# Residual addition after each normalised branch shared between the Vector engine and GpSimd, with its semaphores and addend buffers

A Trainium2 kernel in raw Bass, reviewed for correctness before it was run.

## The reference

~~~python
import jax, jax.numpy as jnp
from jax import lax
import numpy as np
D_MODEL = 1024
BATCH = 1
SEQ = 512
DEPTH = 2
GRID_W = 64
CTX_LEN = 256
N_BRANCH = 3
MIX_W = 512
HEAD_DIM = 64
N_HEADS = MIX_W // HEAD_DIM
CONV_WIDTH = 3
D_DECAY_LORA = 64
D_AAA_LORA = 64
D_GATE_LORA = 128
NA_ROWS = 8
NA_COLS = 16
D_FF = -(-(8 * D_MODEL) // (3 * 256)) * 256
ROPE_THETA = 10000.0
EPS = 1e-6
LN_X_EPS = 64e-5
NEG_INF = -1e30
C_CONV = 3 * MIX_W
C_RWKV = 3 * MIX_W + D_DECAY_LORA + D_AAA_LORA
C_ATTN = 3 * MIX_W
C_GATE = N_BRANCH * D_MODEL
D_IN = C_CONV + C_RWKV + D_GATE_LORA + C_ATTN + C_GATE
IN_SPLITS = [C_CONV, C_CONV + C_RWKV, C_CONV + C_RWKV + D_GATE_LORA, C_CONV + C_RWKV + D_GATE_LORA + C_ATTN]
RWKV_SPLITS = [MIX_W, 2 * MIX_W, 3 * MIX_W, 3 * MIX_W + D_DECAY_LORA]
kernel_name = 'hybrid_conv_rwkv7_natten_dit'
def rms_norm(x, g):
    xf = x.astype(jnp.float32)
    y = xf * lax.rsqrt(jnp.mean(xf * xf, axis=-1, keepdims=True) + EPS)
    return (y * g.astype(jnp.float32)).astype(x.dtype)
def heads(t):
    return t.reshape(t.shape[:-1] + (N_HEADS, HEAD_DIM))
def shift_seq(z, offset):
    if offset == 1:
        return jnp.pad(z[:, :-1], ((0, 0), (1, 0), (0, 0)))
    return jnp.pad(z[:, 1:], ((0, 0), (0, 1), (0, 0)))
def short_conv_mixer(u, conv_w):
    b_gate, c_gate, h = jnp.split(u, 3, axis=-1)
    z = c_gate * h
    zc = conv_w[0] * shift_seq(z, 1) + conv_w[1] * z + conv_w[2] * shift_seq(z, -1)
    return b_gate * zc
def rwkv_scan_inputs(z, mu, w0, w2, a0, a2, k_k, k_a):
    f32 = jnp.float32
    per_dir = []
    for d, offset in enumerate((1, -1)):
        zd = z + mu[d] * (shift_seq(z, offset) - z)
        r, k, v, lw, la = jnp.split(zd, RWKV_SPLITS, axis=-1)
        w_log = -jax.nn.softplus(-(w0[d] + jnp.tanh(lw) @ w2[d])) - 0.5
        decay = jnp.exp(-jnp.exp(w_log.astype(f32)))
        a = jax.nn.sigmoid(a0[d] + la @ a2[d])
        kk = heads(k * k_k).astype(f32)
        kk = kk * lax.rsqrt(jnp.maximum(jnp.sum(kk * kk, axis=-1, keepdims=True), 1e-24))
        k = k * (1.0 + (a - 1.0) * k_a)
        seqs = [heads(t).astype(f32) for t in (r, decay, k, v)] + [-kk, kk * heads(a).astype(f32)]
        if d == 1:
            seqs = [jnp.flip(t, axis=1) for t in seqs]
        per_dir.append(seqs)
    return [jnp.stack(pair, axis=0).transpose(2, 0, 1, 3, 4) for pair in zip(*per_dir)]
def wkv_scan(state0, xs, emit):
    def step(S, inp):
        r, w, k, v, a, b = inp
        sa = jnp.einsum('dbhij,dbhj->dbhi', S, a)
        S = S * w[..., None, :] + sa[..., :, None] * b[..., None, :] + v[..., :, None] * k[..., None, :]
        y = jnp.einsum('dbhij,dbhj->dbhi', S, r) if emit else None
        return S, y
    return lax.scan(step, state0, tuple(xs))
def merge_dirs(t):
    return t[:, 0] + jnp.flip(t[:, 1], axis=0)
def rwkv_readout(ys, xs, lg, r_k, g2, lnx_g, lnx_b):
    f32 = jnp.float32
    r, k, v = xs[0], xs[2], xs[3]
    y = merge_dirs(ys)
    bonus = merge_dirs(jnp.sum(r * k * r_k.astype(f32), axis=-1, keepdims=True) * v)
    mean = jnp.mean(y, axis=-1, keepdims=True)
    var = jnp.mean(jnp.square(y - mean), axis=-1, keepdims=True)
    y = (y - mean) * lax.rsqrt(var + LN_X_EPS) * heads(lnx_g).astype(f32) + heads(lnx_b).astype(f32) + bonus
    T, B = y.shape[0], y.shape[1]
    y = y.transpose(1, 0, 2, 3).reshape(B, T, MIX_W).astype(lg.dtype)
    return y * (jax.nn.sigmoid(lg) @ g2)
def axial_rope(x, row, col):
    def rotate(xp, pos):
        half = xp.shape[-1] // 2
        freqs = ROPE_THETA ** (-jnp.arange(half, dtype=jnp.float32) / half)
        ang = pos.astype(jnp.float32)[:, None] * freqs
        cos, sin = jnp.cos(ang)[None, :, None, :], jnp.sin(ang)[None, :, None, :]
        x1, x2 = jnp.split(xp.astype(jnp.float32), 2, axis=-1)
        return jnp.concatenate([x1 * cos - x2 * sin, x1 * sin + x2 * cos], axis=-1)
    rd = HEAD_DIM // 2
    return jnp.concatenate([rotate(x[..., :rd], row), rotate(x[..., rd:], col)], axis=-1).astype(x.dtype)
def neighbourhood_attention(q, k, v, k_ctx, v_ctx, rpb):
    f32 = jnp.float32
    B, T = q.shape[0], q.shape[1]
    rows = T // GRID_W
    kh = min(NA_ROWS, rows)
    band = kh * GRID_W
    scale = HEAD_DIM ** -0.5
    t = jnp.arange(T)
    q_rot = axial_rope(q, t // GRID_W, t % GRID_W).transpose(0, 2, 1, 3)
    k_rot = axial_rope(k, t // GRID_W, t % GRID_W).transpose(0, 2, 1, 3)
    q_pl = q.transpose(0, 2, 1, 3)
    v_l = v.transpose(0, 2, 1, 3)
    kc = k_ctx.transpose(0, 2, 1, 3)
    vc = v_ctx.transpose(0, 2, 1, 3)
    key_col = jnp.arange(band) % GRID_W
    q_col = jnp.arange(GRID_W)
    col_start = jnp.clip(q_col - NA_COLS // 2, 0, GRID_W - NA_COLS)
    in_win = (key_col[None, :] >= col_start[:, None]) & (key_col[None, :] < col_start[:, None] + NA_COLS)
    dc = jnp.clip(key_col[None, :] - q_col[:, None] + NA_COLS - 1, 0, 2 * NA_COLS - 2)
    def row_block(i):
        row_start = jnp.clip(i - kh // 2, 0, rows - kh)
        qi = lax.dynamic_slice_in_dim(q_rot, i * GRID_W, GRID_W, axis=2)
        qpi = lax.dynamic_slice_in_dim(q_pl, i * GRID_W, GRID_W, axis=2)
        kb = lax.dynamic_slice_in_dim(k_rot, row_start * GRID_W, band, axis=2)
        vb = lax.dynamic_slice_in_dim(v_l, row_start * GRID_W, band, axis=2)
        dr = jnp.broadcast_to(row_start + jnp.arange(band) // GRID_W - i + NA_ROWS - 1, (GRID_W, band))
        bias = rpb[:, dr, dc].astype(f32)
        s_lat = jnp.einsum('bhqd,bhkd->bhqk', qi, kb).astype(f32) * scale + bias
        s_lat = jnp.where(in_win, s_lat, NEG_INF)
        s_ctx = jnp.einsum('bhqd,bhkd->bhqk', qpi, kc).astype(f32) * scale
        p = jax.nn.softmax(jnp.concatenate([s_lat, s_ctx], axis=-1), axis=-1).astype(v.dtype)
        return (jnp.einsum('bhqk,bhkd->bhqd', p[..., :band], vb)
                + jnp.einsum('bhqk,bhkd->bhqd', p[..., band:], vc))
    out = lax.map(row_block, jnp.arange(rows))
    return out.transpose(1, 0, 3, 2, 4).reshape(B, T, MIX_W)
def context_attention(q, k, v):
    s = jnp.einsum('blhd,bmhd->bhlm', q, k).astype(jnp.float32) * HEAD_DIM ** -0.5
    p = jax.nn.softmax(s, axis=-1).astype(v.dtype)
    out = jnp.einsum('bhlm,bmhd->blhd', p, v)
    return out.reshape(out.shape[0], out.shape[1], MIX_W)
def merge_branches(gate_u, branches, w_up, w_o):
    gates = jax.nn.sigmoid(gate_u.reshape(gate_u.shape[:-1] + (N_BRANCH, D_MODEL)))
    proj = jnp.einsum('btnm,nmd->btnd', jnp.stack(branches, axis=-2), w_up)
    return jnp.sum(gates * proj, axis=-2) @ w_o
def swiglu(h, w_in, w_out):
    a, b = jnp.split(h @ w_in, 2, axis=-1)
    return (jax.nn.silu(a) * b) @ w_out
def token_mixing(hx, hc, w_in, conv_w, rwkv_mu, rwkv_w0, rwkv_w2, rwkv_a0, rwkv_a2, rwkv_kk, rwkv_ka,
                 rwkv_rk, rwkv_g2, lnx_g, lnx_b, na_rpb, w_up, w_o, with_ctx_out):
    conv_x, rz_x, lg_x, att_x, gate_x = jnp.split(hx @ w_in, IN_SPLITS, axis=-1)
    conv_c, rz_c, lg_c, att_c, gate_c = jnp.split(hc @ w_in, IN_SPLITS, axis=-1)
    a_x = short_conv_mixer(conv_x, conv_w)
    B = hx.shape[0]
    state0 = jnp.zeros((2, B, N_HEADS, HEAD_DIM, HEAD_DIM), jnp.float32)
    xs_c = rwkv_scan_inputs(rz_c, rwkv_mu, rwkv_w0, rwkv_w2, rwkv_a0, rwkv_a2, rwkv_kk, rwkv_ka)
    state_c, ys_c = wkv_scan(state0, xs_c, with_ctx_out)
    xs_x = rwkv_scan_inputs(rz_x, rwkv_mu, rwkv_w0, rwkv_w2, rwkv_a0, rwkv_a2, rwkv_kk, rwkv_ka)
    _, ys_x = wkv_scan(state_c, xs_x, True)
    b_x = rwkv_readout(ys_x, xs_x, lg_x, rwkv_rk, rwkv_g2, lnx_g, lnx_b)
    q_x, k_x, v_x = [heads(t) for t in jnp.split(att_x, 3, axis=-1)]
    q_c, k_c, v_c = [heads(t) for t in jnp.split(att_c, 3, axis=-1)]
    c_x = neighbourhood_attention(q_x, k_x, v_x, k_c, v_c, na_rpb)
    y_x = merge_branches(gate_x, (a_x, b_x, c_x), w_up, w_o)
    if not with_ctx_out:
        return y_x, None
    a_c = short_conv_mixer(conv_c, conv_w)
    b_c = rwkv_readout(ys_c, xs_c, lg_c, rwkv_rk, rwkv_g2, lnx_g, lnx_b)
    c_c = context_attention(q_c, k_c, v_c)
    y_c = merge_branches(gate_c, (a_c, b_c, c_c), w_up, w_o)
    return y_x, y_c
def setup_inputs(seed: int = 0) -> dict:
    key = jax.random.key(seed)
    ks = jax.random.split(key, 26)
    f32 = jnp.float32
    def nrm(k, shape, s):
        return s * jax.random.normal(k, shape, f32)
    return {
        'x': nrm(ks[0], (BATCH, SEQ, D_MODEL), 1.0),
        'c': nrm(ks[1], (BATCH, D_MODEL), 1.0),
        'ctx': nrm(ks[2], (BATCH, CTX_LEN, D_MODEL), 1.0),
        'c_ctx': nrm(ks[3], (D_MODEL,), 1.0),
        'w_ada': nrm(ks[4], (DEPTH, D_MODEL, 6 * D_MODEL), D_MODEL ** -0.5),
        'b_ada': nrm(ks[5], (DEPTH, 6 * D_MODEL), 0.01),
        'norm_g': 1.0 + nrm(ks[6], (DEPTH, 4, D_MODEL), 0.05),
        'w_in': nrm(ks[7], (DEPTH, D_MODEL, D_IN), D_MODEL ** -0.5),
        'conv_w': nrm(ks[8], (DEPTH, CONV_WIDTH, MIX_W), CONV_WIDTH ** -0.5),
        'rwkv_mu': jax.random.uniform(ks[9], (DEPTH, 2, C_RWKV), f32, 0.0, 1.0),
        'rwkv_w0': jax.random.uniform(ks[10], (DEPTH, 2, MIX_W), f32, -6.0, 0.0),
        'rwkv_w2': nrm(ks[11], (DEPTH, 2, D_DECAY_LORA, MIX_W), 0.1 * D_DECAY_LORA ** -0.5),
        'rwkv_a0': nrm(ks[12], (DEPTH, 2, MIX_W), 0.1),
        'rwkv_a2': nrm(ks[13], (DEPTH, 2, D_AAA_LORA, MIX_W), 0.5 * D_AAA_LORA ** -0.5),
        'rwkv_kk': 0.85 + nrm(ks[14], (DEPTH, MIX_W), 0.05),
        'rwkv_ka': 1.0 + nrm(ks[15], (DEPTH, MIX_W), 0.05),
        'rwkv_rk': nrm(ks[16], (DEPTH, N_HEADS, HEAD_DIM), 0.1),
        'rwkv_g2': nrm(ks[17], (DEPTH, D_GATE_LORA, MIX_W), D_GATE_LORA ** -0.5),
        'lnx_g': 1.0 + nrm(ks[18], (DEPTH, MIX_W), 0.05),
        'lnx_b': nrm(ks[19], (DEPTH, MIX_W), 0.01),
        'na_rpb': nrm(ks[20], (DEPTH, N_HEADS, 2 * NA_ROWS - 1, 2 * NA_COLS - 1), 0.1),
        'w_up': nrm(ks[21], (DEPTH, N_BRANCH, MIX_W, D_MODEL), MIX_W ** -0.5),
        'w_o': nrm(ks[22], (DEPTH, D_MODEL, D_MODEL), D_MODEL ** -0.5),
        'w_ffn_in': nrm(ks[23], (DEPTH, D_MODEL, 2 * D_FF), D_MODEL ** -0.5),
        'w_ffn_out': nrm(ks[24], (DEPTH, D_FF, D_MODEL), D_FF ** -0.5),
    }
def reference(x, c, ctx, c_ctx, w_ada, b_ada, norm_g, w_in, conv_w, rwkv_mu, rwkv_w0, rwkv_w2, rwkv_a0,
              rwkv_a2, rwkv_kk, rwkv_ka, rwkv_rk, rwkv_g2, lnx_g, lnx_b, na_rpb, w_up, w_o, w_ffn_in, w_ffn_out):
    for l in range(DEPTH):
        with_ctx_out = l < DEPTH - 1
        mod_x = (jax.nn.silu(c) @ w_ada[l] + b_ada[l])[:, None, :]
        mod_c = jax.nn.silu(c_ctx) @ w_ada[l] + b_ada[l]
        sh1, sc1, gate1, sh2, sc2, gate2 = jnp.split(mod_x, 6, axis=-1)
        csh1, csc1, cgate1, csh2, csc2, cgate2 = jnp.split(mod_c, 6, axis=-1)
        hx = rms_norm(x, norm_g[l, 0]) * (1.0 + sc1) + sh1
        hc = rms_norm(ctx, norm_g[l, 0]) * (1.0 + csc1) + csh1
        y_x, y_c = token_mixing(hx, hc, w_in[l], conv_w[l], rwkv_mu[l], rwkv_w0[l], rwkv_w2[l], rwkv_a0[l],
                                rwkv_a2[l], rwkv_kk[l], rwkv_ka[l], rwkv_rk[l], rwkv_g2[l], lnx_g[l], lnx_b[l],
                                na_rpb[l], w_up[l], w_o[l], with_ctx_out)
        x = x + gate1 * rms_norm(y_x, norm_g[l, 1])
        hx = rms_norm(x, norm_g[l, 2]) * (1.0 + sc2) + sh2
        x = x + gate2 * rms_norm(swiglu(hx, w_ffn_in[l], w_ffn_out[l]), norm_g[l, 3])
        if with_ctx_out:
            ctx = ctx + cgate1 * rms_norm(y_c, norm_g[l, 1])
            hc = rms_norm(ctx, norm_g[l, 2]) * (1.0 + csc2) + csh2
            ctx = ctx + cgate2 * rms_norm(swiglu(hc, w_ffn_in[l], w_ffn_out[l]), norm_g[l, 3])
    return x
_drawn_inputs = setup_inputs
def setup_inputs(seed=0):
    import zlib
    import numpy as np
    out = dict(_drawn_inputs(seed))
    spreads = {}
    factors = {'rwkv_w2': 8.0, 'rwkv_a0': 5.367, 'lnx_g': 6.225, 'lnx_b': 46.086, 'na_rpb': 24.054}
    for name, (base, spread) in spreads.items():
        noise = np.random.default_rng([zlib.crc32(name.encode()), seed]).standard_normal(out[name].shape)
        drawn = base * np.exp(spread * noise) if base else spread * noise
        out[name] = __import__('jax').numpy.asarray(drawn.astype(out[name].dtype))
    for name, factor in factors.items():
        out[name] = (out[name] * factor).astype(out[name].dtype)
    return out
~~~

## The kernel before

This version passed the check below.

Parts that the change does not touch are left out, as marked.

~~~python
import math
from contextlib import ExitStack
import numpy as np
import concourse.bass as bass
from concourse import mybir
D, SEQ, CTX, DEPTH, MIX, HD, FF = 1024, 512, 256, 2, 512, 64, 2816
P = 128
T = CTX + SEQ
GW, GR = 64, SEQ // 64
NROW, NCOL = 8, 16
KD, KM, NJ = D // P, MIX // P, FF // P
HP = MIX // P
CHUNK = 64
NBLK = T // P
SEGS = [(0, CTX), (CTX, T)]
DSEG = [[(0, CTX), (CTX, T)], [(SEQ, T), (0, SEQ)]]
QCOLS = 16
KCOLS = 32
KEY0 = [0, 8, 24, 32]
VCOL0 = [0, 16, 8, 24, 40, 32, 48]
VARIANT = [0, 1, 1, 2]
RPB = (2 * NROW - 1) * (2 * NCOL - 1)
RPB_PAD = 16
BX = 48
DECAY = math.exp(-0.5)
EPS, LN_EPS = 1e-6, 64e-5
V_NG, V_CW, V_MU, V_MUL, V_W0, V_A0 = 0, 32, 44, 68, 70, 78
V_KK, V_KA, V_RK, V_LG, V_LB = 86, 90, 94, 98, 102
NV = V_LB + HP
NADA = 6 * KD
# ... lines 31 to 71 left out
def program(nc, a, debug=None):
    F = mybir.dt.float32
    R = mybir.dt.float32r
    ALU = mybir.AluOpType
    ACT = mybir.ActivationFunctionType
    AX = mybir.AxisListType.X
    ctx = ExitStack()
    with ctx:
        def sb(name, n):
            return ctx.enter_context(nc.sbuf_tensor(name, [P, n], F))
        def sem(name):
            return ctx.enter_context(nc.semaphore(name))
        side_dram, gates_dram, ddx_dram = a["side_dram"], a["gates_dram"], a["ddx_dram"]
        glob = sb("glob", 4 * P)
        IDENT, MEAN_D, SAME, PERM = [glob[:, j * P:(j + 1) * P] for j in range(4)]
        vec = sb("vec", NV)
        cin = sb("cin", KD * 32)
        pick = sb("pick", 2)
        bada = sb("bada", DEPTH * NADA)
        padded = sb("mod1", NADA * 2 + 4)
        mods = [sb("mod0", NADA * 2), padded[:, 4:]]
        ders = [sb(f"der{l}", 4 * KD * 2) for l in range(DEPTH)]
        one = sb("one", 4)
        def both(name, n):
            with nc.sbuf_tensor(name, [P, n], F) as whole:
                pass
            return whole, ctx.enter_context(nc.sbuf_tensor(name + "_rounded", [P, n], R))
# ... lines 99 to 101 left out
        NA_ = 9216 + 25984
        with nc.sbuf_tensor("arena", [P, NA_], F) as arena:
            pass
        with nc.sbuf_tensor("branches_low", [P, 3 * HP * T], R) as br_lo, nc.sbuf_tensor("branches_high", [P, 3 * HP * T], R) as br_hi:
            pass
        win_hi = ctx.enter_context(nc.sbuf_tensor("branch_weights_high", [P, 3 * 8 * P], R))
        sb("arena_low", NJ * T - 3 * 8 * P)
        hx_hi, hx_lo, w_parts = [ctx.enter_context(nc.sbuf_tensor(name, [P, n], R))
                                 for name, n in (("hx_high", KD * T), ("hx_low", KD * T), ("weight_parts", 4 * 8 * P))]
        sb("arena_high", NA_ - NJ * T - 2 * KD * T - 4 * 8 * P)
        banks = ctx.enter_context(nc.psum_tensor("banks", [P, 8 * 512], F))
        bank = [banks[:, i * 512:(i + 1) * 512] for i in range(8)]
        RES = resid[:, :].rearrange("p (k t) -> p k t", k=KD)
        HX = hx[:, :].rearrange("p (k t) -> p k t", k=KD)
        CIN = cin[:, :].rearrange("p (k s) -> p k s", s=32)
        MOD = [x[:, :].rearrange("p (j s) -> p j s", s=2) for x in mods]
        DER = [x[:, :].rearrange("p (n k s) -> p n k s", n=4, s=2) for x in ders]
# ... lines 119 to 125 left out
        BR = arena[:, 0:3 * HP * T].rearrange("p (n k t) -> p n k t", n=3, k=HP)
        WS0 = 3 * HP * T
        FFN_END = NJ * T + 2 * KD * T + 4 * 8 * P
        norm_ws = Carve(FFN_END)
        NSQ = [norm_ws(T), norm_ws(T)]
        norm_ws = Carve(2 * KD * T)
        NRS = norm_ws(T)
        norm_ws = Carve(KD * T)
        NTMP, WHOLE = [[norm_ws(T) for _ in range(2)]], [[norm_ws(T) for _ in range(4)]]
        norm_ws = Carve(NJ * T + KD * T + 4 * T)
        SQUARES = [norm_ws(T) for _ in range(4)]
# ... lines 137 to 140 left out
        slab_full = [sem(f"slab_full_{s}") for s in range(4)]
        slab_used = [sem(f"slab_used_{s}") for s in range(4)]
        silu_done = sem("silu_done")
        ada_prod = Count(sem("ada_products"), 4)
        ada_copy = Count(sem("ada_copied"), 4, primed=1)
        ada_moved = Count(sem("ada_rows_in_sbuf"), 4)
        ada_cols = Count(sem("ada_columns_made"), 4)
        late_prod = Count(sem("late_ada_products"), HP, 4)
        late_copy = Count(sem("late_ada_copied"), HP, 4, primed=1)
        sq_made = Count(sem("squares_made"), 8)
        sq_used = Count(sem("squares_used"), 8)
        rs_made = sem("rms_made")
        added = Count(sem("residual_tiles_added"), KD)
        norm_whole = Count(sem("norm_tiles_whole"), KD)
        norm_high = {e: Count(sem(f"norm_tiles_rounded_{e}"), KD // 2) for e in ("act", "dve")}
        norm_rest = {e: Count(sem(f"norm_rests_{e}"), n) for e, n in (("pool", KD - 2), ("dve", 2))}
        lora_high = sem("lora_weights_rounded")
        resid_kept = [sem(f"residual_tile_{k}_in_dram") for k in range(KD)]
        resid_back = sem("residual_loaded_again")
        ap_scaled = Count(sem("norm_scaled"), KD)
        LOGEXP, SIGMOID, SILU = "natural_log_exp_and_others", "sigmoid_and_others", "silu_and_others"
        segs_of = lambda l, all_tokens=False: [0, 1] if (l == 0 or all_tokens) else [1]
        nbar = {}
        PHASES = 3
        def phase_barrier(e, name):
# ... lines 166 to 168 left out
        STREAM = []
        for l in range(DEPTH):
            if l == 0:
                STREAM.append(((l, "ada"), 4, (1, 1, 1, 1)))
# ... lines 173 to 191 left out
        def products(outs, blocks, rhs, segs, done_before=None):
            for s in segs:
                for k, w in enumerate(blocks):
                    last = nc.tensor.matmul(outs[s], w, rhs(k, s), start=(k == 0), stop=(k == len(blocks) - 1))
                    if done_before is not None:
                        last.then_inc(done_before, 1)
                        done_before = None
# ... lines 199 to 205 left out
        MIX_HI, MIX_LO = [x[:, :].rearrange("p (k t) -> p k t", k=KD) for x in (hx_r, resid_r)]
        WIN_HI = [win_hi[:, s * 8 * P:(s + 1) * 8 * P] for s in range(3)]
# ... lines 208 to 212 left out
        def hx_products(outs, slot, segs, done_before=None):
            for s in segs:
                for k in range(KD):
                    first, last = hx_product(outs[s], WIN_HI[slot], slots_r[slot], k, s)
                    if done_before is not None:
                        first.then_inc(done_before, 1)
                        done_before = None
# ... lines 220 to 222 left out
        def sync_program(sp):
            def load(l, phase, s, i, k, src, cols=8 * P):
                sp.wait_ge(slab_used[s], nth(l, phase, s, i, k) + 1)
                sp.dma_start(slots[s][:, 0:cols], src.rearrange("a p n -> p (a n)")).then_inc(slab_full[s], 16)
            def tile(name, l, j):
                return a[name][l, bass.ds(j, 1), :, :]
            for l in range(DEPTH):
                if l == 0:
                    with sp.Fori(0, 4) as i:
                        for s in range(4):
                            load(l, "ada", s, i, 0, tile("w_ada", l, i * 4 + s))
                for s in range(2):
                    load(l, "lora", s, 0, 0, a["w_lora"][l, s:s + 1, :, :])
                if l:
                    for k in range(KD):
                        sp.wait_ge(added.sem, added.ready(1, k))
                        sp.dma_start(a["resid_dram"][:, k * T:(k + 1) * T], RES[:, k, :]).then_inc(resid_kept[k], 16)
                stage_sp(sp, l, PRO, -1, 0)
                for hp in range(HP - 1):
                    stage_sp(sp, l, BODY, hp, hp + 1)
                stage_sp(sp, l, TAIL, HP - 1, HP)
                sp.wait_ge(phase_end, 4 * (PHASES * l + 1))
                load_bias(sp, l, 0)
                with sp.Fori(0, HP) as hp:
                    for k in range(2):
                        if l == 0:
                            for s in range(4):
                                load(l, "late_ada", s, hp, k, tile("w_ada", l, hp * 8 + (2 * KD + 4 * k + s)))
# ... lines 251 to 269 left out
        def each_out_slab(e, h, body, after_first=None):
            body(h, 0, 0, 0)
            if after_first is not None:
                after_first()
            with e.Fori(0, NJ // 4 - 1) as i:
# ... lines 275 to 287 left out
        def add_bias(l, j, n, ps):
            return nc.vector.tensor_tensor(MOD[l][:, bass.ds(j, n), :], ps.rearrange("p (j s) -> p j s", s=2),
                                           bada[:, bass.ds(j + l * NADA, n)].unsqueeze(2).to_broadcast([P, n, 2]), ALU.add)
        ROWS0 = arena[:, NJ * T:NJ * T + 4 * P]
        def ada_pe(pe, l):
# ... lines 293 to 314 left out
        def scales(dve, l, which):
            for n in which:
                part, is_scale = [(1, True), (2, False), (4, True), (5, False)][n]
                g = vec[:, V_NG + n * KD:V_NG + (n + 1) * KD].unsqueeze(2).to_broadcast([P, KD, 2])
                nc.vector.scalar_tensor_tensor(out=DER[l][:, n], in0=MOD[l][:, part * KD:(part + 1) * KD, :], scalar=1.0 if is_scale else 0.0,
                                               in1=g, op0=ALU.add, op1=ALU.mult)
            dve.drain()
        def square_of(use, k):
            return SQUARES[k] if use % 4 == 3 and k < 4 else NSQ[k % 2]
        def stats_bank(use):
            return pair((4, 6, 4, 0)[use % 4])
        def square(act, use, k, src, dst, reuse=True):
            if reuse and k >= 2:
                act.wait_ge(sq_used.sem, sq_used.ready(use, k - 2))
            return nc.scalar.activation(dst, src, ACT.Square)
        def rms_act(act, use, segs):
            act.wait_ge(sq_used.sem, sq_used.ready(use, KD - 1))
            for s in segs:
                nc.scalar.activation(NRS[:, SEGS[s][0]:SEGS[s][1]], stats_bank(use)[s], ACT.Ln, bias=one[:, 0:1])
            act.drain()
            lo = SEGS[segs[0]][0]
            nc.scalar.activation(NRS[:, lo:T], NRS[:, lo:T], ACT.Exp, scale=-0.5).then_inc(rs_made, 1)
        def stats_act(act, use, segs, after, between):
            lo = SEGS[segs[0]][0]
            for k in range(KD):
                if after is not None:
                    act.wait_ge(added.sem, added.ready(after, k))
                square(act, use, k, RES[:, k, lo:T], NSQ[k % 2][:, lo:T]).then_inc(sq_made.sem, 1)
                if k in (0, 3):
                    between(k // 3)
            rms_act(act, use, segs)
        def stats_pe(pe, use, segs, tiles=range(KD)):
            for k in tiles:
                pe.wait_ge(sq_made.sem, sq_made.ready(use, k))
                for s in segs:
                    last = nc.tensor.matmul(stats_bank(use)[s], MEAN_D, square_of(use, k)[:, SEGS[s][0]:SEGS[s][1]], start=(k == 0), stop=(k == KD - 1))
                last.then_inc(sq_used.sem, 1)
        def evict_and_square(act, l, half, use, k, ps, dst, segs, reuse):
            for s in segs:
                gain = ders[l][:, (half * 2 + 1) * KD * 2 + k * 2 + s:(half * 2 + 1) * KD * 2 + k * 2 + s + 1]
                nc.scalar.activation(dst[:, SEGS[s][0]:SEGS[s][1]], ps[s], ACT.Copy, scale=gain)
            for s in segs:
                last = square(act, use, k, ps[s], square_of(use, k)[:, SEGS[s][0]:SEGS[s][1]], reuse and s == segs[0])
            last.then_inc(sq_made.sem, 1)
        REST_DVE = (3, 6)
        def rest_place(k):
            e = "dve" if k in REST_DVE else "pool"
            return e, sum((x in REST_DVE) == (k in REST_DVE) for x in range(k))
        def wait_rest(engine, use, k):
            e, i = rest_place(k)
            engine.wait_ge(norm_rest[e].sem, norm_rest[e].ready(use, i))
        def wait_high(engine, use, k):
            e = norm_high["dve" if k % 2 else "act"]
            engine.wait_ge(e.sem, e.ready(use, k // 2))
        def of_norm(half):
            return (MIX_HI, MIX_LO) if half == 0 else (HX_HI, HX_LO)
        def affine(use, half, k, s):
            i = half * 2 * KD * 2 + k * 2 + s
            j = half * 3 * KD * 2 + k * 2 + s
            return ders[use // 2][:, i:i + 1], mods[use // 2][:, j:j + 1]
        def norm_rest_of(engine, e, use, half, k, lo):
            wait_high(e, use, k)
            e.wait_ge(norm_whole.sem, norm_whole.ready(use, k))
            if use == 2:
                e.wait_ge(resid_kept[k], 16)
            high, rest = of_norm(half)
            place, _ = rest_place(k)
            engine.tensor_tensor(rest[:, k, lo:T], WHOLE[half][k % 4][:, lo:T], high[:, k, lo:T], ALU.subtract).then_inc(norm_rest[place].sem, 1)
        def norm_dve(dve, use, half, segs):
            lo = SEGS[segs[0]][0]
            dve.wait_ge(rs_made, 2 * use + 1)
            for k in range(KD):
                if k >= 2:
                    scaled_used = norm_whole if k % 2 else norm_high["act"]
                    dve.wait_ge(scaled_used.sem, scaled_used.ready(use, k - 2 if k % 2 else k // 2 - 1))
                nc.vector.tensor_tensor(NTMP[half][k % 2][:, lo:T], RES[:, k, lo:T], NRS[:, lo:T], ALU.mult).then_inc(ap_scaled.sem, 1)
                if k % 2:
                    dve.drain()
                    for s in segs:
                        gain, shift = affine(use, half, k, s)
                        last = nc.vector.tensor_scalar(of_norm(half)[0][:, k, SEGS[s][0]:SEGS[s][1]], NTMP[half][k % 2][:, SEGS[s][0]:SEGS[s][1]], gain, shift, ALU.mult, ALU.add)
                    last.then_inc(norm_high["dve"].sem, 1)
                    dve.drain()
                if k == 4:
                    norm_rest_of(nc.vector, dve, use, half, 3, lo)
            norm_rest_of(nc.vector, dve, use, half, 6, lo)
            dve.drain()
        def norm_act(act, use, half, segs):
            for k in range(KD):
                act.wait_ge(ap_scaled.sem, ap_scaled.ready(use, k))
                if k >= 4:
                    wait_rest(act, use, k - 4)
                for s in segs:
                    gain, shift = affine(use, half, k, s)
                    last = nc.scalar.activation(WHOLE[half][k % 4][:, SEGS[s][0]:SEGS[s][1]], NTMP[half][k % 2][:, SEGS[s][0]:SEGS[s][1]], ACT.Identity, bias=shift, scale=gain)
                last.then_inc(norm_whole.sem, 1)
                if k % 2 == 0:
                    for s in segs:
                        gain, shift = affine(use, half, k, s)
                        last = nc.scalar.activation(of_norm(half)[0][:, k, SEGS[s][0]:SEGS[s][1]], NTMP[half][k % 2][:, SEGS[s][0]:SEGS[s][1]], ACT.Identity, bias=shift, scale=gain)
                    last.then_inc(norm_high["act"].sem, 1)
        def norm_pool(pool, use, half, segs):
            for k in range(KD):
                if k not in REST_DVE:
                    norm_rest_of(nc.gpsimd, pool, use, half, k, SEGS[segs[0]][0])
        def wait_normed(pe, use, k):
            wait_high(pe, use, k)
            wait_rest(pe, use, k)
        def add_dve(dve, use, half, segs, Y):
            lo = SEGS[segs[0]][0]
            dve.wait_ge(rs_made, 2 * use + 2)
            if half == 0:
                dve.wait_ge(resid_back, 16 * (use // 2 + 1))
            for k in range(KD + 1):
                if k < KD:
                    nc.vector.tensor_tensor(NTMP[half][k % 2][:, lo:T], Y[:, k, lo:T], NRS[:, lo:T], ALU.mult)
                if k:
                    nc.vector.tensor_tensor(RES[:, k - 1, lo:T], RES[:, k - 1, lo:T], NTMP[half][(k - 1) % 2][:, lo:T], ALU.add).then_inc(added.sem, 1)
                dve.drain()
        ZSEG = [(1, 1 + CTX), (2 + CTX, 2 + T)]
        def conv_step(dve, l, i, j):
            def tile(k, s):
                return CT[:, k, SEGS[s][0]:SEGS[s][1]]
            dve.drain()
            if j == 0:
                dve.wait_ge(conv_loaded.sem, conv_loaded.ready(l, i, 16))
            for s in segs_of(l):
                (c0, c1), (z0, z1) = SEGS[s], ZSEG[s]
                w = [vec[:, bass.ds(i + (V_CW + k * HP), 1)] for k in range(3)]
                if j == 0:
                    nc.vector.tensor_tensor(ZP[:, z0:z1], tile(1, s), tile(2, s), ALU.mult)
                elif j == 1:
                    nc.vector.tensor_scalar(CA[:, c0:c1], ZP[:, z0:z1], w[1], None, ALU.mult)
                elif j < 4:
                    off, wk = ((-1, w[0]), (1, w[2]))[j - 2]
                    nc.vector.scalar_tensor_tensor(out=CA[:, c0:c1], in0=ZP[:, z0 + off:z1 + off], scalar=wk, in1=CA[:, c0:c1], op0=ALU.mult, op1=ALU.add)
                else:
                    last = nc.vector.tensor_tensor(BR[:, 0, bass.ds(i, 1), c0:c1].rearrange("p a t -> p (a t)"), tile(0, s), CA[:, c0:c1], ALU.mult)
# ... lines 453 to 455 left out
        RC = rw(11 * CHUNK + 2 * T)
        FIRST = RC[:, 0:2 * CHUNK]
        GMASK = RC[:, 2 * CHUNK:6 * CHUNK].rearrange("p (x t) -> p x t", x=4)
        LEVEL = [RC[:, (5 + m) * CHUNK:(6 + m) * CHUNK] for m in range(1, 6)]
        KEEP = [RC[:, 11 * CHUNK + d * T:11 * CHUNK + (d + 1) * T] for d in range(2)]
        ZL = rw(T + 3)
        LD = rw(2 * T).rearrange("p (d t) -> p d t", d=2)
        SG = rw(T)
        A_, V_, B_, K_, R_ = (0, 1), (3, 2), (4, 7), (5, 6), (8, 9)
        YD = rw(2 * T).rearrange("p (d t) -> p d t", d=2)
        DC = rw(HP * 4 * NBLK)
        RI = [rw(4 * CHUNK).rearrange("p (d x t) -> p d x t", d=2, x=2) for _ in range(2)]
        ST = rw(2 * HD).rearrange("p (d j) -> p d j", d=2)
        W1 = T + 1
        TSEG = [(0, CTX), (CTX + 1, W1)]
        ZR = [rw(T + 3) for _ in range(3)]
        wide = rw(10 * W1)
        TMP = [wide[:, i * W1:(i + 1) * W1] for i in range(8)]
        E2, E3 = [wide[:, i * W1:(i + 1) * W1] for i in (8, 9)]
        SMALL = rw(3 * P)
        STG = rw(2 * 10 * CHUNK).rearrange("p (j o t) -> p j o t", j=2, o=10)
        BROW = rw(P)
        ROWS = [slots[3][:, :], rw(8 * P)]
        NORM_AT = rw.at
        UU = [rw(6 * 2 * CHUNK).rearrange("p (x h t) -> p x h t", x=6, h=2) for _ in range(2)]
        U_N, U_K, U_R, U_BK = 0, 1, (2, 3), (4, 5)
        QV = [rw(4 * HD).rearrange("p (d h j) -> p d h j", d=2, h=2) for _ in range(2)]
        XX = [rw(4 * CHUNK).rearrange("p (x h t) -> p x h t", x=2, h=2) for _ in range(2)]
        T1 = [rw(2 * CHUNK).rearrange("p (h t) -> p h t", h=2) for _ in range(2)]
        WR = [rw(4 * HD).rearrange("p (h o j) -> p h o j", h=2, o=2) for _ in range(2)]
        ZZ = [rw(2 * HD).rearrange("p (h j) -> p h j", h=2) for _ in range(2)]
        GM = [rw(4 * CHUNK).rearrange("p (d x t) -> p d x t", d=2, x=2) for _ in range(2)]
        SPILL = [rw(T) for _ in range(3)]
        norm_ws = Carve(NORM_AT)
        NTMP.insert(0, [norm_ws(T) for _ in range(2)])
        WHOLE.insert(0, [norm_ws(T) for _ in range(4)])
        assert norm_ws.at <= rw.at
        def bonus(hq):
            return BR[:, 1, bass.ds(hq, 1), :].rearrange("p a t -> p (a t)")
        NT = 12
        GAPS = 14
        PRO, BODY, TAIL = "pro", "body", "tail"
# ... lines 498 to 514 left out
        def tiles_of(l, s):
            return tuple(sum(s in tile_segs(l, st, t) for t in range(NT)) for st in (PRO, BODY, TAIL))
        class Meter:
            def __init__(self, sem, per):
# ... lines 519 to 545 left out
        w_low = Count(sem("mix_weight_rests"), HP + 1, NT)
        seg_prod = [Meter(sem(f"tile_products_{s}"), [tiles_of(l, s) for l in range(DEPTH)]) for s in range(2)]
        seg_taken = [Meter(sem(f"tile_taken_{s}"), [tiles_of(l, s) for l in range(DEPTH)]) for s in range(2)]
        spilled = [Meter(sem(f"tile_in_dram_{b}"), [(48, 48, 64)] * DEPTH) for b in range(3)]
# ... lines 550 to 557 left out
        NPE, NDV, NAC = 16, 13, 6
# ... lines 559 to 585 left out
        def lora_pool(pool, l):
            for s in range(2):
                pool.wait_ge(lora_high, 2 * l + s + 1)
                nc.gpsimd.tensor_tensor(slots_r[s][:, :], slots[s][:, :], WIN_HI[s], ALU.subtract).then_inc(slab_split[s], 1)
        def lora_act_(act, l):
            act.wait_ge(lora_mix, 3 * l + 1)
# ... lines 592 to 624 left out
        OMKA = omka[:, :]
        COST = [0.36, 0.68]
        SHARE = [2.6] + [1.25] * 10 + [1.2, 0.9, 0.9]
# ... lines 628 to 853 left out
        def stage_dve(dve, l, st, hp, hq):
# ... lines 855 to 964 left out
            def readout():
# ... lines 966 to 969 left out
                dve.wait_ge(stored[2].sem, stored[2].ready(l, ready, 64))
                nc.vector.tensor_tensor(TMP[0][:, 0:T], YD[:, 0, :], YD[:, 1, :], ALU.add).then_inc(post_dve.sem, 1)
                yield at(("sum", 0))
                dve.wait_ge(stored[1].sem, stored[1].ready(l, ready, 64))
# ... lines 974 to 1003 left out
        HEAD_TILE = [1, 0, 2]
# ... lines 1005 to 1079 left out
        def block_pe(pe, l, hp, n, fill):
            it = hp * NBLK + n
            A, B, C = [[bank[3 * j + x] for j in range(2)] for x in range(3)]
            HALF = [slice(h * HD, (h + 1) * HD) for h in range(2)]
# ... lines 1084 to 1174 left out
        def block_act(act, l, hp, n, between, after_readout, read):
            it = hp * NBLK + n
            A, C = [[bank[3 * j + x] for j in range(2)] for x in (0, 2)]
# ... lines 1178 to 1214 left out
        def block_dve(dve, l, hp, n, between):
            it = hp * NBLK + n
            A, B = [[bank[3 * j + x] for j in range(2)] for x in range(2)]
# ... lines 1218 to 1223 left out
            for j in range(2):
# ... lines 1225 to 1230 left out
                xx = XX[j].rearrange("p x h t -> p (x h) t")
                nc.vector.tensor_tensor(xx, xx, bc(RI[j][:, 0, 1], 4), ALU.add).then_inc(blk_dve[j].sem, 1)
            between(0)
            for m in range(1, 6):
# ... lines 1235 to 1238 left out
                for j in range(2):
# ... lines 1240 to 1242 left out
                    else:
                        x, ps = XX[j][:, 1].rearrange("p h t -> p (h t)"), B[j][:, 2 * CHUNK:4 * CHUNK]
                    nc.vector.tensor_tensor(x, x, ps, ALU.add).then_inc(blk_dve[j].sem, 1)
                between(2 * m)
            between(11)
# ... lines 1248 to 1299 left out
        AC = at(2 * SEQ + 3 * 256)
        COS, SIN = AC[:, 0:SEQ], AC[:, SEQ:2 * SEQ]
        NEG = [AC[:, 2 * SEQ + j * 256:2 * SEQ + (j + 1) * 256] for j in range(3)]
        QKV = at(12 * T).rearrange("p (j t) -> p j t", j=12)
        QZ = at(2 * 2 * SEQ).rearrange("p (e o q) -> p e o q", e=2, o=2)
        QC = at(2 * CTX).rearrange("p (e q) -> p e q", e=2)
        KR = at(SEQ)
        VS = at(T)
        VA = at(9 * P).rearrange("p (j c) -> p j c", j=9)
        RT = [at(SEQ), at(SEQ)]
        BIAS = at(2 * GR * BX).rearrange("p (e r x) -> p e r x", e=2, r=GR)
        BN = at(2 * 3 * 256).rearrange("p (e v c r) -> p e v c r", e=2, v=3, c=KCOLS)
        SX = [at(512) for _ in range(3)]
        PX = [at(512) for _ in range(2)]
        PT = [at(512) for _ in range(2)]
        SM = [at(4) for _ in range(3)]
        AROW = at(512)
        CT = hx[:, 0:3 * T].rearrange("p (j t) -> p j t", j=3)
        ZP = hx[:, 3 * T:4 * T + 3]
        CA = hx[:, 5 * T:6 * T]
        SIDE = side_dram.rearrange("(h j) p t -> h p j t", h=HP)
# ... lines 1321 to 1336 left out
        NU = [12, 8]
# ... lines 1338 to 1353 left out
        SB = [0, 1, 6]
# ... lines 1355 to 1419 left out
        SCALE = HD ** -0.5
# ... lines 1421 to 1563 left out
        MG = HX
        MG_HI, MG_LO = [x[:, :].rearrange("p (k t) -> p k t", k=KD) for x in (hx_lo, hx_r)]
        BR_HI, BR_LO = [x[:, :].rearrange("p (n k t) -> p n k t", n=3, k=HP) for x in (br_hi, br_lo)]
        GATE = [mg(3 * T).rearrange("p (n t) -> p n t", n=3) for _ in range(2)]
        MT = NSQ[0]
        W_HI, W_LO = [[w_parts[:, (2 * n + b) * 8 * P:(2 * n + b + 1) * 8 * P] for b in range(2)] for n in range(2)]
        NM = 6
# ... lines 1571 to 1616 left out
        def merge_pool(pool, l):
            with pool.Fori(0, KD // 2) as i:
                for u in range(NM):
                    pool.wait_ge(m_high.sem, m_high.ready(l, i, u + 1))
                    nc.gpsimd.tensor_tensor(W_LO[u % 2][:, 0:KM * P], slots[u % 3][:, 0:KM * P], W_HI[u % 2][:, 0:KM * P], ALU.subtract).then_inc(m_low.sem, 1)
                    pool.drain().then_inc(slab_used[u % 3], 1)
        def merge_dve(dve, l):
# ... lines 1624 to 1651 left out
        Y = arena[:, 0:KD * T].rearrange("p (k t) -> p k t", k=KD)
# ... lines 1653 to 1681 left out
        def out_pool(pool, l):
            for m in range(KD):
                pool.wait_ge(y_high.sem, y_high.ready(l, 0, m + 1))
                nc.gpsimd.tensor_tensor(W_LO[m % 2], slots[m % 4][:, :], W_HI[m % 2], ALU.subtract).then_inc(y_low.sem, 1)
                pool.drain().then_inc(slab_used[m % 4], 1)
        ff = Carve(0)
        MID = ff(NJ * T).rearrange("p (j t) -> p j t", j=NJ)
        ff(2 * KD * T)
        HX_HI, HX_LO = [x[:, :].rearrange("p (k t) -> p k t", k=KD) for x in (hx_hi, hx_lo)]
        MID_HI, MID_LO = [[x[:, b * 2 * T:(b + 1) * 2 * T].rearrange("p (k t) -> p k t", k=2) for b in range(2)] for x in (hx_hi, hx_lo)]
        ff(4 * 8 * P)
        SL = [ff(T) for _ in range(2)]
        YF = HX
# ... lines 1695 to 1699 left out
        NS = NJ // 2
# ... lines 1701 to 1761 left out
        def ffn_act(act, l):
            act.preload_act_table_set(SILU)
            def four_tiles(i, opening):
                for t in range(2):
                    for u in (2 * t, 2 * t + 1):
                        if not (opening and t == 0):
                            act.wait_ge(f_prod.sem, f_prod.ready(l, i, u - 1))
                            ffn_round(act, l, i, u)
                    act.wait_ge(f_prod.sem, f_prod.ready(l, i, 2 * t + 1))
                    act.wait_ge(f_mid.sem, f_mid.free(l, i, t + 1))
                    for s in segs_of(l):
                        last = nc.scalar.activation(SL[t][:, SEGS[s][0]:SEGS[s][1]], pair(4 * t)[s], ACT.Silu)
                    last.then_inc(f_silu.sem, 1)
# ... lines 1775 to 1784 left out
            def copy_half(h):
                for t in range(4):
                    act.wait_ge(g_prod, 8 * l + 4 * h + t + 1)
                    evict_and_square(act, l, 1, 4 * l + 3, 4 * h + t, pair(2 * t), YF[:, 4 * h + t], segs_of(l), h == 1 and t >= 2)
            each_out_slab(act, 0, slab)
            each_out_slab(act, 1, slab, lambda: copy_half(0))
            copy_half(1)
        def ffn_rest(pool, l, i, u):
            pool.wait_ge(f_high.sem, f_high.ready(l, i, u + 1))
            nc.gpsimd.tensor_tensor(W_LO[u % 2], slots[u][:, :], W_HI[u % 2], ALU.subtract).then_inc(f_low.sem, 1)
            pool.drain().then_inc(slab_used[u], 1)
        def ffn_pool(pool, l):
            for u in (2, 3):
                ffn_rest(pool, l, 0, u)
            with pool.Fori(0, NJ // 2 - 1) as i:
                for u in range(4):
                    ffn_rest(pool, l, i + 1, u)
            def slab(h, m, s, idx):
                pool.wait_ge(o_high, slab_no(l, h, m) + 1)
                nc.gpsimd.tensor_tensor(W_LO[part(h, s)], slots[s][:, :], W_HI[part(h, s)], ALU.subtract).then_inc(o_low, 1)
                pool.drain().then_inc(slab_used[s], 1)
            for h in range(2):
                each_out_slab(pool, h, slab)
        def ffn_dve(dve, l):
            lo = SEGS[segs_of(l)[0]][0]
            dve.sem_inc(f_mid.sem, 2)
            with dve.Fori(0, NJ // 2) as i:
                for t in range(2):
                    dve.wait_ge(f_silu.sem, f_silu.ready(l, i, t + 1))
                    dve.wait_ge(f_prod.sem, f_prod.ready(l, i, 2 * t + 2))
                    for s in segs_of(l):
                        c0, c1 = SEGS[s]
                        last = nc.vector.tensor_tensor(MID[:, bass.ds(i * 2 + t, 1), c0:c1].rearrange("p a t -> p (a t)"), pair(4 * t + 2)[s], SL[t][:, c0:c1], ALU.mult)
# ... lines 1818 to 1828 left out
        LOADS = 5
        blk = ctx.enter_context(nc.Block())
        @blk.tensor
        def _(pe):
            for s in range(4):
                pe.sem_inc(slab_used[s], 1)
            pe.wait_ge(s_load, 16 * LOADS)
            for l in range(DEPTH):
                if l == 0:
                    ada_pe(pe, l)
                rwkv_pe(pe, l); phase_barrier(pe, "pe")
                attn_pe(pe, l); phase_barrier(pe, "pe")
                merge_pe(pe, l); phase_barrier(pe, "pe")
                out_pe(pe, l)
                stats_pe(pe, 4 * l + 2, segs_of(l))
                ffn_pe(pe, l)
                pe.wait_ge(sq_made.sem, sq_made.ready(4 * l + 3, 4))
                stats_pe(pe, 4 * l + 3, segs_of(l))
                if l < DEPTH - 1:
                    stats_pe(pe, 4 * l + 4, [0, 1])
        @blk.sync
        def _(sp):
            sync_program(sp)
            for k in range(KD):
                sp.wait_ge(added.sem, added.ready(2 * DEPTH - 1, k))
                sp.dma_start(a["out"][:, k * SEQ:(k + 1) * SEQ], RES[:, k, CTX:T]).then_inc(s_out, 16)
            sp.wait_ge(s_out, 16 * KD)
        @blk.scalar
        def _(act):
            act.wait_ge(s_load, 16 * LOADS)
            nc.scalar.activation(cin[:, :], cin[:, :], ACT.Silu).then_inc(silu_done, 1)
            act.preload_act_table_set(LOGEXP)
            stats_act(act, 0, [0, 1], None, lambda s: None)
            for s in range(2):
                lora_round(act, 0, s)
            for l in range(DEPTH):
                norm_act(act, 2 * l, 0, [0, 1])
                rwkv_act(act, l); phase_barrier(act, "act")
                attn_act(act, l); phase_barrier(act, "act")
                merge_act(act, l); phase_barrier(act, "act")
                out_act(act, l)
                stats_act(act, 4 * l + 2, segs_of(l), 2 * l, lambda u: ffn_round(act, l, 0, u))
                norm_act(act, 2 * l + 1, 1, segs_of(l))
                ffn_act(act, l)
                rms_act(act, 4 * l + 3, segs_of(l))
                if l < DEPTH - 1:
                    stats_act(act, 4 * l + 4, [0, 1], 2 * l + 1, lambda s: lora_round(act, l + 1, s))
        @blk.vector
        def _(dve):
# ... lines 1878 to 1881 left out
            ada_dve(dve, 0)
            for l in range(DEPTH):
                norm_dve(dve, 2 * l, 0, [0, 1])
                rwkv_dve(dve, l); phase_barrier(dve, "dve")
# ... lines 1886 to 1890 left out
                merge_dve(dve, l); phase_barrier(dve, "dve")
                add_dve(dve, 2 * l, 0, segs_of(l), Y)
                norm_dve(dve, 2 * l + 1, 1, segs_of(l))
                if l < DEPTH - 1:
                    ada_dve(dve, l + 1)
                ffn_dve(dve, l)
                add_dve(dve, 2 * l + 1, 1, segs_of(l), YF)
        @blk.gpsimd
        def _(pool):
            for dst, name in ((glob, "glob"), (cin, "cin"), (resid, "x"), (bada, "b_ada"), (pick, "pick")):
                pool.dma_start(dst[:, :], a[name]).then_inc(s_load, 16)
            pool.dma_start(vec[:, :], a["vec"][0, :, :]).then_inc(s_wload, 16)
            for l in range(DEPTH):
                lora_pool(pool, l)
                norm_pool(pool, 2 * l, 0, [0, 1])
                pool.dma_start(RC, a["rwkv_tables"]).then_inc(rw_tables, 16)
                rwkv_pool(pool, l)
                phase_barrier(pool, "pool")
                load_qkv(pool, 0)
                pool.dma_start(AC, a["attn_tables"]).then_inc(at_tables, 16)
                pool.dma_start(resid[:, :], a["resid_dram"] if l else a["x"]).then_inc(resid_back, 16)
                load_conv(pool, 0)
                pool.wait_ge(at_tables, 16 * (l + 1))
                attn_pool(pool, l)
                phase_barrier(pool, "pool")
                if l < DEPTH - 1:
                    pool.dma_start(vec[:, :], a["vec"][l + 1, :, :]).then_inc(s_wload, 16)
                merge_pool(pool, l); phase_barrier(pool, "pool")
                out_pool(pool, l)
                for u in range(2):
                    ffn_rest(pool, l, 0, u)
                norm_pool(pool, 2 * l + 1, 1, segs_of(l))
                ffn_pool(pool, l)
def arrays():
    return {
        "glob": (P, 4 * P), "rwkv_tables": (P, 11 * CHUNK + 2 * T), "attn_tables": (P, 2 * SEQ + 768),
        "x": (P, KD * T), "cin": (P, KD * 32), "pick": (P, 2), "b_ada": (P, DEPTH * NADA), "vec": (DEPTH, P, NV), "rpb": (DEPTH, 2 * RPB_PAD + 10 * RPB),
        "w_ada": (DEPTH, NADA, P, 8 * P), "w_lora": (DEPTH, 2, P, 8 * P), "w_mix": (DEPTH, 15 * HP, P, 8 * P), "w_small": (DEPTH, HP + 1, P, 3 * P),
        "w_up": (DEPTH, 3 * KD, P, KM * P),
        "w_out": (DEPTH, KD, P, 8 * P), "w_ffn_in": (DEPTH, 2 * NJ, P, 8 * P), "w_ffn_out": (DEPTH, NJ, P, 8 * P),
    }
def layout(x, c, ctx, c_ctx, w_ada, b_ada, norm_g, w_in, conv_w, rwkv_mu, rwkv_w0, rwkv_w2, rwkv_a0, rwkv_a2,
           rwkv_kk, rwkv_ka, rwkv_rk, rwkv_g2, lnx_g, lnx_b, na_rpb, w_up, w_o, w_ffn_in, w_ffn_out):
    out = dict(zip(("glob", "rwkv_tables", "attn_tables"), constants()))
    def chan(v):
        v = np.asarray(v)
# ... lines 1937 to 1940 left out
    out["pick"] = np.tile(np.eye(32, 2, dtype=np.float32), (4, 1))
    zero = np.zeros((P, P), np.float32)
    vecs, rpbs = [], []
    streams = {k: [] for k in arrays() if k.startswith("w_")}
    for l in range(DEPTH):
        mu = rwkv_mu[l]
        vecs.append(np.concatenate([
# ... lines 1948 to 1995 left out
def build(nc):
    F = mybir.dt.float32
    a = {}
    for name, shape in arrays().items():
        a[name] = nc.dram_tensor("in_" + name, list(shape), F, kind="ExternalInput").ap()
    a["side_dram"] = nc.dram_tensor("side_projections", [6 * HP, P, T], F, kind="Internal").ap()
    a["gates_dram"] = nc.dram_tensor("gate_projections", [3 * KD, P, T], F, kind="Internal").ap()
    a["ddx_dram"] = nc.dram_tensor("chunk_inputs", [HP * 2 * NBLK, P, 10, CHUNK], F, kind="Internal").ap()
    a["resid_dram"] = nc.dram_tensor("residual_kept", [P, KD * T], F, kind="Internal").ap()
    a["out"] = nc.dram_tensor("out", [P, KD * SEQ], F, kind="ExternalOutput").ap()
# ... lines 2006 to 2016 left out
~~~

## The change

The change shortens the residual-add stretch on the Vector engine by giving two of the eight residual tiles, 2 and 5, to GpSimd. The Vector engine still scales every branch tile by the RMS factor. It leaves the scaled tiles 2 and 5 in two `WHOLE` buffers, where `add_pool` picks them up and adds them to `RES` while the Vector engine goes on. Completion is counted per engine, and `wait_added` lets the squares, the residual store and the output store wait on the right counter for each tile.

~~~diff
--- before.py
+++ after.py
@@ -149,9 +149,11 @@
         late_copy = Count(sem("late_ada_copied"), HP, 4, primed=1)
         sq_made = Count(sem("squares_made"), 8)
         sq_used = Count(sem("squares_used"), 8)
         rs_made = sem("rms_made")
-        added = Count(sem("residual_tiles_added"), KD)
+        ADD_POOL = (2, 5)
+        added = {e: Count(sem(f"residual_tiles_added_{e}"), n) for e, n in (("dve", KD - 2), ("pool", 2))}
+        add_scaled = Count(sem("residual_addends_scaled"), 2)
         norm_whole = Count(sem("norm_tiles_whole"), KD)
         norm_high = {e: Count(sem(f"norm_tiles_rounded_{e}"), KD // 2) for e in ("act", "dve")}
         norm_rest = {e: Count(sem(f"norm_rests_{e}"), n) for e, n in (("pool", KD - 2), ("dve", 2))}
         lora_high = sem("lora_weights_rounded")
@@ -234,9 +236,9 @@
                 for s in range(2):
                     load(l, "lora", s, 0, 0, a["w_lora"][l, s:s + 1, :, :])
                 if l:
                     for k in range(KD):
-                        sp.wait_ge(added.sem, added.ready(1, k))
+                        wait_added(sp, 1, k)
                         sp.dma_start(a["resid_dram"][:, k * T:(k + 1) * T], RES[:, k, :]).then_inc(resid_kept[k], 16)
                 stage_sp(sp, l, PRO, -1, 0)
                 for hp in range(HP - 1):
                     stage_sp(sp, l, BODY, hp, hp + 1)
@@ -333,13 +335,16 @@
                 nc.scalar.activation(NRS[:, SEGS[s][0]:SEGS[s][1]], stats_bank(use)[s], ACT.Ln, bias=one[:, 0:1])
             act.drain()
             lo = SEGS[segs[0]][0]
             nc.scalar.activation(NRS[:, lo:T], NRS[:, lo:T], ACT.Exp, scale=-0.5).then_inc(rs_made, 1)
+        def wait_added(e, use, k):
+            by = added["pool" if k in ADD_POOL else "dve"]
+            e.wait_ge(by.sem, by.ready(use, sum((x in ADD_POOL) == (k in ADD_POOL) for x in range(k))))
         def stats_act(act, use, segs, after, between):
             lo = SEGS[segs[0]][0]
             for k in range(KD):
                 if after is not None:
-                    act.wait_ge(added.sem, added.ready(after, k))
+                    wait_added(act, after, k)
                 square(act, use, k, RES[:, k, lo:T], NSQ[k % 2][:, lo:T]).then_inc(sq_made.sem, 1)
                 if k in (0, 3):
                     between(k // 3)
             rms_act(act, use, segs)
@@ -426,12 +431,21 @@
             if half == 0:
                 dve.wait_ge(resid_back, 16 * (use // 2 + 1))
             for k in range(KD + 1):
                 if k < KD:
-                    nc.vector.tensor_tensor(NTMP[half][k % 2][:, lo:T], Y[:, k, lo:T], NRS[:, lo:T], ALU.mult)
-                if k:
-                    nc.vector.tensor_tensor(RES[:, k - 1, lo:T], RES[:, k - 1, lo:T], NTMP[half][(k - 1) % 2][:, lo:T], ALU.add).then_inc(added.sem, 1)
+                    last = nc.vector.tensor_tensor(addend(half, k)[:, lo:T], Y[:, k, lo:T], NRS[:, lo:T], ALU.mult)
+                    if k in ADD_POOL:
+                        last.then_inc(add_scaled.sem, 1)
+                if k and k - 1 not in ADD_POOL:
+                    nc.vector.tensor_tensor(RES[:, k - 1, lo:T], RES[:, k - 1, lo:T], addend(half, k - 1)[:, lo:T], ALU.add).then_inc(added["dve"].sem, 1)
                 dve.drain()
+        def addend(half, k):
+            return WHOLE[half][ADD_POOL.index(k)] if k in ADD_POOL else NTMP[half][k % 2]
+        def add_pool(pool, use, half, segs):
+            lo = SEGS[segs[0]][0]
+            for i, k in enumerate(ADD_POOL):
+                pool.wait_ge(add_scaled.sem, add_scaled.ready(use, i))
+                nc.gpsimd.tensor_tensor(RES[:, k, lo:T], RES[:, k, lo:T], addend(half, k)[:, lo:T], ALU.add).then_inc(added["pool"].sem, 1)
         ZSEG = [(1, 1 + CTX), (2 + CTX, 2 + T)]
         def conv_step(dve, l, i, j):
             def tile(k, s):
                 return CT[:, k, SEGS[s][0]:SEGS[s][1]]
@@ -1849,9 +1863,9 @@
         @blk.sync
         def _(sp):
             sync_program(sp)
             for k in range(KD):
-                sp.wait_ge(added.sem, added.ready(2 * DEPTH - 1, k))
+                wait_added(sp, 2 * DEPTH - 1, k)
                 sp.dma_start(a["out"][:, k * SEQ:(k + 1) * SEQ], RES[:, k, CTX:T]).then_inc(s_out, 16)
             sp.wait_ge(s_out, 16 * KD)
         @blk.scalar
         def _(act):
@@ -1900,8 +1914,10 @@
             for dst, name in ((glob, "glob"), (cin, "cin"), (resid, "x"), (bada, "b_ada"), (pick, "pick")):
                 pool.dma_start(dst[:, :], a[name]).then_inc(s_load, 16)
             pool.dma_start(vec[:, :], a["vec"][0, :, :]).then_inc(s_wload, 16)
             for l in range(DEPTH):
+                if l:
+                    add_pool(pool, 2 * l - 1, 1, segs_of(l - 1))
                 lora_pool(pool, l)
                 norm_pool(pool, 2 * l, 0, [0, 1])
                 pool.dma_start(RC, a["rwkv_tables"]).then_inc(rw_tables, 16)
                 rwkv_pool(pool, l)
@@ -1916,12 +1932,14 @@
                 if l < DEPTH - 1:
                     pool.dma_start(vec[:, :], a["vec"][l + 1, :, :]).then_inc(s_wload, 16)
                 merge_pool(pool, l); phase_barrier(pool, "pool")
                 out_pool(pool, l)
-                for u in range(2):
-                    ffn_rest(pool, l, 0, u)
+                ffn_rest(pool, l, 0, 0)
+                add_pool(pool, 2 * l, 0, segs_of(l))
+                ffn_rest(pool, l, 0, 1)
                 norm_pool(pool, 2 * l + 1, 1, segs_of(l))
                 ffn_pool(pool, l)
+            add_pool(pool, 2 * DEPTH - 1, 1, segs_of(DEPTH - 1))
 def arrays():
     return {
         "glob": (P, 4 * P), "rwkv_tables": (P, 11 * CHUNK + 2 * T), "attn_tables": (P, 2 * SEQ + 768),
         "x": (P, KD * T), "cin": (P, KD * 32), "pick": (P, 2), "b_ada": (P, DEPTH * NADA), "vec": (DEPTH, P, NV), "rpb": (DEPTH, 2 * RPB_PAD + 10 * RPB),
~~~

## The check

The check is the build for the chip, then a run in the instruction-level simulator with its race detector on. The run must end, and the outputs must be finite and agree with the reference within bounds. The ways it can end:

A. it passes
B. a data race: two accesses to the same memory (SBUF, PSUM or DRAM) that nothing orders, a PSUM bank conflict among them
C. a semaphore race: a wait that different increments can meet, or an increment or clear that is not ordered with a wait and can change what the wait sees
D. deadlock or hang: instructions wait on each other for ever, whether the build finds the cycle, the simulator stops, or the run times out
E. NaN or inf turns up in an output or on the way
F. wrong values: finite, but they differ from the reference by more than the check allows
G. a read of memory that was never written or still holds another tile's data, or an access out of bounds
H. the build refuses the kernel: no space, an operand or instruction that the hardware rules do not allow, or a check of the builder such as low-precision accumulation
I. the chip stops the program with an error

## The review, before the run

**Counts.** `added["dve"]` gets six increments per use (tiles 0, 1, 3, 4, 6, 7). `added["pool"]` gets two. `wait_added` ranks tile k inside its own class, so tile 5 waits for the second pool increment and tile 6 for the fifth DVE one. `add_scaled` gets two increments per use. `add_pool` runs for uses 0, 1, 2 and 3 in that order, the last at the end of the pool program. Each semaphore has one producer engine. Safe.

**Deadlock.** Pool runs `ffn_rest(pool, l, 0, 0)`, then `add_pool`, then `ffn_rest(pool, l, 0, 1)`. The first needs `ffn_round` u=0, which ACT runs after the square of tile 0, a DVE tile. ACT then waits at tile 2 for pool, whose add needs only `add_scaled`. `add_dve` waits on nothing from pool inside its loop. The second `ffn_rest` needs ACT past tile 3, after pool's tile 2. No cycle.

**RES.** DVE passes `resid_back` before it increments `add_scaled`, so pool's read of the reloaded residual is ordered transitively. The two engines touch different tiles. Safe.

**NTMP.** Tiles 2 and 5 skip it. The others are written in trip k and read in trip k+1 after `dve.drain()`. Safe.

**WHOLE, half 1.** `norm_ws = Carve(KD * T)` puts NTMP[1] at 6144..7680 and WHOLE[1][0..1] at 7680..9216. That lies inside MID, whose last reads come before `rs_made`. It is clear of NRS (12288..13056) and of `win_hi` (0..3072), which `lora_round` fills meanwhile. The later RC load is ordered behind pool's add through squares, stats and norm. Safe.

**WHOLE, half 0.** This deserves the least trust. These buffers are carved at `NORM_AT = rw.at`.
- The start of `rw` is not shown. `bonus` keeps BR[:,1] (3072..6144) alive during the phase, so `rw` starts at 6144 or later.
- The visible carves up to NORM_AT (RC 2240, ZL 771, LD 1536, SG 768, YD 1536, DC 96, RI 512, ST 128, ZR 2313, wide 7690, SMALL 384, STG 1280, BROW 128, ROWS 1024) sum to 20406.
- With a start of 6144, NORM_AT is 26550. NTMP[0] is 26550..28086, WHOLE[0][0] is 28086..28854 and WHOLE[0][1] is 28854..29622.
- The remaining carves add 6400. The arena of 35200 columns therefore caps the start at 8394, so a later start only moves these buffers further up.

`w_parts` begins at NJ*T + 2*KD*T = 29184, so W_HI[0] is 29184..30208. WHOLE[0][1], the addend of tile 5, covers its first 438 columns.

W_HI[0] is live at that moment. `stats_act(act, 4 * l + 2, ..., lambda u: ffn_round(act, l, 0, u))` rounds the first FFN slab right after the square of tile 0. `ffn_rest` then reads `W_HI[u % 2]`, and PE needs it until the first FFN products. DVE's trip 5 writes `addend(half, 5)`. In `add_dve` DVE has waited only for `rs_made` and `resid_back`, both before any `ffn_round`. Nothing orders ACT's write or pool's `ffn_rest` read of W_HI[0] against this DVE write. Conversely, ACT waits only for tile 0 before it writes.

The old version was safe here, because NTMP[0] ends at 28086, still inside `hx_lo`, which is free by then. If `rw` started late enough for NTMP[0] to touch W_HI, the old version would have raced too. Over the whole remaining range, WHOLE[0][1] still overlaps W_HI[0].

The engines run independent streams joined only by semaphores (the Trainium skill, "Trainium Architecture — The Big Picture"), so program position gives no protection. The clash occurs at layer 0's first residual add, and the race detector should report it before outputs are compared. Without the detector, part of the first FFN weight slab would hold scaled activations.

**Numerics and build.** The arithmetic is unchanged. GpSimd sees only SBUF operands. The shapes match, and `addend` is defined before any engine body calls it.

A 0.05, B 0.87, C 0.01, D 0.02, E 0.01, F 0.02, G 0.01, H 0.01, I 0.00

Forecast: B

## The result

The version failed with a data race.

~~~text
RaceCondition: Single-core race (core 0)
WRITE(arena) without proper synchronization with prior op READ(weight_parts) which is Pool instruction #208, but this WRITE is only synchronized with Pool instructions through #207.
Prior Instruction I-32743 :  PL TensorTensor wait:S[ffn_weights_rounded]>=1 out=[dt.float32r@weight_parts_set+2048:[[4096, 128], [1, 1024]]] in=[dt.float32@slot0_set:[[1024, 128], [1, 1024]], dt.float32r@weight_parts_set:[[4096, 128], [1, 1024]]] op=AluOpType.subtract  update:S[ffn_weight_rests]++1
Current Instruction I-29921 : DVE TensorTensor out=[dt.float32@arena_set+28854:[[35200, 128], [1, 768]]] in=[dt.float32@arena_set+3840:[[35200, 128], [1, 768]], dt.float32@arena_set+12288:[[35200, 128], [1, 768]]] op=AluOpType.mult  update:S[residual_addends_scaled]++1
~~~

## The repair

A later version passed the same check. Against the failing version:

~~~diff
--- before.py
+++ after.py
@@ -433,19 +433,19 @@
             for k in range(KD + 1):
                 if k < KD:
                     last = nc.vector.tensor_tensor(addend(half, k)[:, lo:T], Y[:, k, lo:T], NRS[:, lo:T], ALU.mult)
                     if k in ADD_POOL:
                         last.then_inc(add_scaled.sem, 1)
                 if k and k - 1 not in ADD_POOL:
                     nc.vector.tensor_tensor(RES[:, k - 1, lo:T], RES[:, k - 1, lo:T], addend(half, k - 1)[:, lo:T], ALU.add).then_inc(added["dve"].sem, 1)
                 dve.drain()
         def addend(half, k):
-            return WHOLE[half][ADD_POOL.index(k)] if k in ADD_POOL else NTMP[half][k % 2]
+            return WHOLE[1 - half][ADD_POOL.index(k)] if k in ADD_POOL else NTMP[1 - half][k % 2]
         def add_pool(pool, use, half, segs):
             lo = SEGS[segs[0]][0]
             for i, k in enumerate(ADD_POOL):
                 pool.wait_ge(add_scaled.sem, add_scaled.ready(use, i))
                 nc.gpsimd.tensor_tensor(RES[:, k, lo:T], RES[:, k, lo:T], addend(half, k)[:, lo:T], ALU.add).then_inc(added["pool"].sem, 1)
         ZSEG = [(1, 1 + CTX), (2 + CTX, 2 + T)]
         def conv_step(dve, l, i, j):
             def tile(k, s):
                 return CT[:, k, SEGS[s][0]:SEGS[s][1]]
~~~

## Why

**The fault.** The failing version takes the addends of tiles 2 and 5 from `WHOLE[half][ADD_POOL.index(k)]`. For half 0 that is `WHOLE[0]`, carved with `norm_ws = Carve(NORM_AT)` after the two `NTMP[0]` tiles. Those addresses suit the norm at the start of a layer. They do not suit the add after the output projection, because part of the FFN weight area is in use by then.

**The addresses.** T is 768.
- The message puts the DVE output at `arena_set+28854`, 768 columns, so it covers 28854..29622.
- Its inputs are 3840 = 5*768, which is `Y[:, 5]`, and 12288 = 2*KD*T, which is `NRS`. This is therefore the scaling of tile 5 in `add_dve`, written to `WHOLE[0][1]`. All 768 columns are written, so both segments are present, which is layer 0.
- `weight_parts` starts at NJ*T + 2*KD*T = 16896 + 12288 = 29184, and its first 1024 columns are `W_HI[0]`.
- The overlap is 29184..29622, which is 438 columns per partition.
- The addend of tile 2 is at 28086..28854. It ends below 29184 and does not touch the weights.

**The order of events.** DVE scales tile 0 in trip k=0 and adds it in trip k=1. That add lets ACT square tile 0. ACT then runs `ffn_round(act, l, 0, u)` for u=0, through `between(k // 3)` in `stats_act`. Pool's `ffn_rest(pool, l, 0, 0)` waits for that and computes `slots[u] - W_HI[0]` into `W_LO[0]`. This is the prior instruction in the message, with `ffn_weights_rounded>=1` and the read at `weight_parts_set`.

Meanwhile DVE goes on to trip k=5 and writes `addend(half, 5)`. In `add_dve` it has waited only for `rs_made` and `resid_back`, both satisfied before this weight slab is rounded. The new semaphore `add_scaled` runs from DVE to Pool and tells DVE nothing about Pool. DVE is therefore synchronised with Pool only through #207, while the read is #208.

By the code shown, with the body of `ffn_round` left out, ACT's rounding write to `W_HI[0]` is also unordered against the DVE write. The message names only the Pool read.

**The version before.** It kept every half-0 addend in `NTMP[0]`, at 26550..28086, inside `hx_lo` and below `weight_parts`. Moving two addends up into `WHOLE[0]` created the overlap.

**The repair.** `WHOLE[1 - half]` puts half 0's two Pool addends in `WHOLE[1]`, at 7680..9216. That is above `Y` (0..6144) and below `NRS` (12288..13056), far from `weight_parts`. The shared bytes are gone, so this cures the fault and does not merely silence the check.

The other effects of the changed line do not touch the reported pair:
- `NTMP[1 - half]` moves half 0's other addends to 6144..7680. The old place ended at 28086 and did not reach the weights.
- Half 1 now uses `NTMP[0]` and `WHOLE[0]`, including the same 438 columns. By then DVE has waited for the `rs_made` that follows all eight squares of the FFN output, so the weight parts have been consumed. The passing run agrees.

A smaller candidate, not run, is to use `WHOLE[1]` for the Pool addends in both halves and leave `NTMP[half]` alone.

**Not settled.** The run stopped at the first race, so the failing version's half-1 placement and layer 1 were never reached. By arithmetic, layer 1's half-0 add would hit the same 438 columns. The values the failing version would have produced were not shown.

## On a chip

It would very likely do harm: in the reported order the DVE write replaces 438 columns of the rounded first FFN slab before the FFN products, which need the normalised tiles and so come later, and with the other order ACT's rounding can overwrite the addend of tile 5. This rests on the code, with the bodies of `ffn_round` and `ffn_pe` left out, and on the Trainium skill's "Trainium Architecture — The Big Picture", which calls unsynchronised access by independent engines to the same memory a real hazard.

## The review in hindsight

The review was right, and the deciding step was turning buffer names into column numbers. It summed the `rw` carves to 20406, put `WHOLE[0][1]` at 28854..29622, and set that against `w_parts` at 29184. The tool's `arena_set+28854` matches exactly, as do tile 5, layer 0 and the Pool read in `ffn_rest`.

The start of `rw` was in a line left out. The review closed that gap by bounding the start from `bonus` below and the arena size above, and by using the fact that the earlier version passed. It then listed DVE's only waits, `rs_made` and `resid_back`, and saw that neither covers `ffn_round` or `ffn_rest`.

It also described both directions of the clash, ACT's write as well as Pool's read; the tool reported one of them.

## What to carry to other kernels

When a change gives a scratch buffer a second use at another point of the program, compute its address range in numbers and compare it with every tensor that shares the arena and is live at the new time, including tensors allocated under other names. A buffer that was safe for its first user proves nothing about the second. Then list the waits the writing engine has actually passed: a new semaphore from producer to consumer orders that pair in one direction only, and does not order the producer's write behind work the consumer or a third engine has in flight on the same bytes.
